# A change to a kernel

A Trainium2 kernel in raw Bass. Each change is traced through the code before it is run; then its result is given, and at the end why.

## The inputs

From the reference program:

~~~python
D_MODEL = 1024
BATCH = 1
SEQ = 512
DEPTH = 1
PLE_DIM = 256
M_HEADS = 4
M_HEAD_DIM = 128
M_WIDTH = M_HEADS * M_HEAD_DIM
M_CHUNK = 64
A_HEADS = 8
A_KV_GROUPS = 2
A_HEAD_DIM = 64
A_WIDTH = A_HEADS * A_HEAD_DIM
KV_WIDTH = A_KV_GROUPS * A_HEAD_DIM
CMP_BLOCK = 32
CMP_STRIDE = 16
CMP_HIDDEN = 128
SEL_BLOCK = 64
N_SELECT = 16
WINDOW = 512
A_Q_BLOCK = 32
ALIBI_MAX = 8.0
MIX_WIDTH = M_WIDTH + A_WIDTH
IN_WIDTH = 4 * M_WIDTH + 2 * M_HEADS + A_WIDTH + 6 * KV_WIDTH + 3 * A_HEADS
D_FF = 2048
CONV_WIDTH = 3
EPS = 1e-6
NEG = -1e30
BIG = 1e30
DEPTH_2 = 2
GRID_W = 64
N_META = 16
HEAD_DIM = 64
ATTN_HEADS = 8
ATTN_KV_HEADS = 2
ATTN_GROUP = ATTN_HEADS // ATTN_KV_HEADS
ATTN_WIDTH = ATTN_HEADS * HEAD_DIM
ATTN_KV_WIDTH = ATTN_KV_HEADS * HEAD_DIM
NA_HEADS = 8
NA_WIDTH = NA_HEADS * HEAD_DIM
NA_KH_MAX = 8
NA_KW = 16
Q_BLOCK = 128
ROPE_THETA = 10000.0
IN_COLS = ATTN_WIDTH * 2 + ATTN_KV_WIDTH * 2 + NA_WIDTH * 4 + D_MODEL * 2
_drawn_inputs = setup_inputs
def setup_inputs(seed=0):
    out = dict(first_inputs(seed))
    for name, value in second_inputs(seed + 1).items():
        if name != "x":
            out[name + "_2"] = value
    return out
def setup_inputs(seed=0):
    import zlib
    import numpy as np
    out = dict(_drawn_inputs(seed))
    spreads = {}
    factors = {'mlstm_norm_g': 3.014,
     'cmp_pos_k': 8.0,
     'cmp_pos_v': 8.0,
     'conv_b': 6.287,
     'ple_norm_g': 7.346,
     'norm_g_2': 6.982,
     'q_norm_g_2': 8.0,
     'k_norm_g_2': 8.0,
     'na_rpb_2': 8.0}
    for name, (base, spread) in spreads.items():
        noise = np.random.default_rng([zlib.crc32(name.encode()), seed]).standard_normal(out[name].shape)
        drawn = base * np.exp(spread * noise) if base else spread * noise
        out[name] = __import__('jax').numpy.asarray(drawn.astype(out[name].dtype))
    for name, factor in factors.items():
        out[name] = (out[name] * factor).astype(out[name].dtype)
    return out
~~~

## The kernel

This version passes the check below. Parts that the changes do not touch are left out, as marked.

~~~python
import math
from contextlib import ExitStack
import concourse.bass as bass
import numpy as np
from concourse import mybir
F32, F32R, BF16 = mybir.dt.float32, mybir.dt.float32r, mybir.dt.bfloat16
ALU, ACT, AX = mybir.AluOpType, mybir.ActivationFunctionType, mybir.AxisListType
P = 128
S, D = 512, 1024
KT, TT = D // P, S // P
EPS, NEG = 1e-6, -1e30
PLE, FF = 256, 2048
MH, MD = 4, 128
AH, AG, AD = 8, 2, 64
NH = 8
CB, CS, CH = 32, 16, 128
NC = (S - CB) // CS + 1
MW, AW, KW = MH * MD, AH * AD, AG * AD
Z_MQ, Z_MK, Z_MV, Z_MO = 0, MW, 2 * MW, 3 * MW
Z_MI = 4 * MW
Z_AQ = Z_MI + 2 * MH
Z_KC = Z_AQ + AW
Z_VC, Z_KS, Z_VS, Z_KX, Z_VX = (Z_KC + i * KW for i in range(1, 6))
Z_AG = Z_KC + 6 * KW
FOUR_ROWS = 4 * 4 * S
META = 16
T2 = S + META
HALF = T2 // 2
ROW = 576
GW, ROWS = 64, S // 64
NAW = 16
QB = P // ROWS
C_QA, C_KA, C_VA, C_ZA = 0, 512, 640, 768
# ... lines 34 to 39 stand in the diff
    dist = (S - P) + q[:, None] - np.arange(S)[None, :]
    out["ndist"] = np.where(dist >= 0, -dist, NEG)
    head = (q[:, None] // AD) * (AH // AG) + np.arange(AH // AG)[None, :]
    out["qscale"] = AD ** -0.5 * 2.0 ** (head + 1.0)
    out["later"] = np.where(q[None, :] >= q[:, None], 0.0, NEG)
    t = (np.arange(TT)[None, :] * P + q[:, None])[:, :, None, None]
    end = np.arange(32)[None, None, None, :] * CS + CB - 1
    slope = (2.0 ** -(np.arange(AH) + 1.0))[None, None, :, None]
    ok = (end <= t) & (np.arange(32) < NC)
    out["cbias"] = np.where(ok, -slope * (t - end), NEG) + 0 * slope
    out["cvalid"] = (ok + 0 * end)[:, :, 0, :]
    out["hsel"] = (q[:, None] // AD == np.arange(2)[None, :])
    blk = q[:, None] // META
    out["own_pair"] = (blk % 2 * 4 + blk // 2 == np.arange(AH)[None, :])
    out["own_head"] = (blk == np.arange(AH)[None, :])
    out["spread"] = ((q[:, None] % 64 == q[None, :] % META) & (q[:, None] % 64 < META))
    inv = (np.float32(10000.0) ** (-np.arange(0, 32, 2, dtype=np.float32) / np.float32(32))).astype(np.float32)
    n = np.arange(S)
    row = np.concatenate([n % ROWS, np.zeros(META, int)]).astype(np.float32)
    col = np.concatenate([n // ROWS, np.zeros(META, int)]).astype(np.float32)
    ang = np.concatenate([row[None] * inv[:, None]] * 2 + [col[None] * inv[:, None]] * 2)
    out["cos"] = np.tile(np.cos(ang), (2, 1))
    out["sin"] = np.tile(np.sin(ang), (2, 1)) * np.where(q[:, None] % 32 < 16, -1.0, 1.0)
    cc, jj = (q // ROWS)[:, None], (np.arange(2 * P) // ROWS)[None, :]
    for name, b in (("na_first", 0), ("na_inner", 1), ("na_last", GW // QB - 1)):
        c, j = QB * b + cc, QB * b - 8 + jj
        start = np.clip(c - NAW // 2, 0, GW - NAW)
        out[name] = np.where((j >= start) & (j < start + NAW), 0.0, NEG)
    sel = np.zeros((P, MH, P))
    for h in range(MH):
        sel[h, h] = 1.0
    out["pick"] = sel
    return {k: np.asarray(v, np.float32).reshape(P, -1) for k, v in out.items()}
PARAMS = [("ln1", 8), ("ln2", 8), ("ple", 8), ("fin1", 8), ("conv_w", 48), ("conv_b", 16), ("mnorm", 4),
          ("pe_k", 32), ("pe_v", 32), ("gate_b", 2), ("norm_a", 8), ("norm_b", 8), ("fin2", 8),
          ("qg_a", 1), ("qg_b", 1), ("kg_a", 1), ("kg_b", 1)]
def offsets(pairs):
    at, out = 0, {}
    for name, n in pairs:
        out[name] = (at, n)
        at += n
    return out, at
class Tally:
    def step(self, *operands, **options):
        return self
    matmul = transpose = activation = dma_start = then_inc = wait_ge = memset = step
    tensor_tensor = tensor_scalar = scalar_tensor_tensor = tensor_copy = reciprocal = step
    stream_shuffle = reduce_max = reduce_sum = tensor_tensor_scan = tensor_tensor_reduce = step
# ... lines 88 to 93 left out
    def wait_ge(self, sem, value):
        if self.passed.get(sem.name, 0) < value:
            self.e.wait_ge(sem, value)
            self.passed[sem.name] = value
# ... lines 98 to 113 left out
    def at(self, *event):
        return self.sem, self.value[event] if self.counted else self.value.get(event, self.step)
# ... lines 116 to 120 left out
    def at(self, *event):
        for s in self.signals:
            if s.has(*event):
                return s.at(*event)
        assert not self.signals[0].counted, event
        return self.signals[0].at(*event)
# ... lines 127 to 141 left out
def program(nc, A):
    ctx = ExitStack()
    with ctx:
        def semaphore(name):
            return ctx.enter_context(nc.semaphore(name))
        PE, AC, DV, PO, SP = queues = [Queue(e, n) for e, n in (
            (nc.tensor, "pe"), (nc.scalar, "act"), (nc.vector, "dve"), (nc.gpsimd, "pool"), (nc.sync, "sp"))]
# ... lines 149 to 168 left out
        def place(name, shape, dt, at):
            t = nc.alloc_sbuf_tensor_at(name, shape, dt, offset=at)
            n = 2 if dt == BF16 else 4
            return t, at + n * math.prod(shape[1:]) + (-n * math.prod(shape[1:])) % 64
# ... lines 173 to 191 left out
        ident, ones = fixed("identity", [P, P]), fixed("ones", [P, P])
# ... lines 193 to 207 left out
        bank = ctx.enter_context(nc.psum_tensor("bank", [P, 8, 512], F32))
        x_rows, _ = place("x_rows", [P, TT, D], F32, g_at)
        c = R
        mqT, c = place("mq", [P, MH, S], F32, c)
        mkT, c = place("mk", [P, MH, S], F32, c)
        mv, c = place("mv", [P, TT, MH, MD + 1], F32, c)
        mo, c = place("mo_gate", [P, TT, MW], F32, c)
        g4, c = place("gate_rows", [MH, 5, S], F32, c)
        ag_rows, _ = place("branch_gate_rows", [P, S], F32, c)
        negM, c = place("neg_M", [P, S], F32, c)
        decay, c = place("decay", [P, 2, S], F32, c)
        WT, c = place("mlstm_weights", [P, 2, TT, S], F32, c)
        assert c <= R_END, c
        row_1, pieces_1 = WT[:, :, TT - 1, 0:S // 2], [WT[:, i, TT - 1, 0:S // 2] for i in range(2)]
        gr = {n: g4[:, i, :] for i, n in enumerate(("f", "a", "b", "i", "m"))}
        c = g_at
        aqT, c = place("aq", [P, 4, S], F32, c)
        kvT, c = place("kv", [P, 4, S], F32, c)
        vs, c = place("vs", [P, 2, TT, KW], F32, c)
        ag, c = place("ag", [P, TT, 3 * AH], F32, c)
        col4, c = place("gate_columns", [P, 3, TT, MH], F32, c)
        msq, c = place("m_square", [P, 2, TT, MH], F32, c)
        late, c = place("later", [P, P], F32, c)
        pick, c = place("pick", [P, MH, P], F32, c)
        den, c = place("mlstm_den", [P, 4], F32, c)
        diag0, c = place("diag0", [P, 2, P], F32, c)
        msq_of, c = place("square_scratch", [P, P], F32, c)
        ndist, c = place("distance", [P, S], F32, c)
        cb, c = place("cmp_bias", [P, TT, AH * 32], F32, c)
        cv, c = place("cmp_valid", [P, TT, 32], F32, c)
        cw2, c = place("cmp_w2", [P, 2, 2 * AD], F32, c)
        assert c <= g_end, c - g_at
        vT, _ = place("v_features", [P, S], F32, work_at)
        c = work_at
        block, c = place("cmp_blocks", [P, CB // 2, 2 * NC], F32, c)
        hid, c = place("cmp_hidden", [P, 4, 32], F32, c)
        assert c <= R
        nsa_at = R + 3 * FOUR_ROWS + 4 * TT * MH * (MD + 1)
        a_sum, c = place("a_features", [P, 4, S], F32, R)
        sc_s, pr_s, pt_s = ([[None] * 2 for _ in range(2)] for _ in range(3))
        pr_at, pt_at, sc_at = c, R + 2 * FOUR_ROWS, work_at
        for n in range(2):
            for g in range(2):
                pr_s[n][g], pr_at = place(f"probs{n}_{g}", [P, S], F32, pr_at)
                pt_s[n][g], pt_at = place(f"probsT{n}_{g}", [P, TT, P], F32, pt_at)
                sc_s[n][g], sc_at = place(f"scores{n}_{g}", [P, S], F32, sc_at)
        assert pr_at <= R + 2 * FOUR_ROWS and pt_at <= nsa_at - FOUR_ROWS and sc_at <= R
        nstat, c = place("softmax_stats", [P, 6, 3, AH], F32, nsa_at)
        part, c = place("branch_part", [P, 512], F32, c)
        m_rows = [None, None]
        for n in range(2):
# ... lines 259 to 265 stand in the diff
        masks, after_masks = place("na_masks", [P, 3, 2 * P], F32, c)
        mask_at = R_END - 3 * 2 * 2 * P - 2 * P
        mask_at -= mask_at % 64
        maskb, c = place("na_mask16", [P, 3, 2 * P], BF16, mask_at)
        idb, _ = place("ident16", [P, P], BF16, c)
        c = R
        NB = 3
        conv, acc_, th = [None] * NB, [None] * NB, [None] * NB
        for n in range(NB):
            conv[n], c = place(f"conv_in{n}", [P, S + 2], F32, c)
            acc_[n], c = place(f"conv_out{n}", [P, S], F32, c)
            th[n], c = place(f"conv_tanh{n}", [P, S], F32, c)
        gate, c = place("ple_gate", [P, 4, S], F32, c)
        row_2, c = place("norm_row", [P, S], F32, c)
        assert c <= nsa_at
        A_hi, c = place("a_hi", [P, 4, S], F32R, after_masks)
        A_lo, c = place("a_lo", [P, 4, S], F32R, c)
        assert wide_end <= after_masks
        for n in range(2):
            n_factor[n], c = place(f"branch_factor{n}", [P, 4, P], F32, c)
        assert c <= R_END, (c, R_END)
        pp, c = place("p_projected", [P, KT, S], F32, after_masks)
        gain_sq = [None, None]
        for n in range(2):
            gain_sq[n], c = place(f"gained_squares{n}", [P, S], F32, c)
        assert c <= mask_at
        acc_g = tmp
        class Layer:
            pass
        layers, g_at_of = [], (h_at, g_at)
        for l in range(2):
            y, L = Layer(), "ab"[l]
            layers.append(y)
            y.L, y.last, y.n_out = L, l == 1, S if l == 1 else T2
            y.oa_hi, c = place(f"oa_hi_{L}", [P, 4, ROW], F32R, g_at if y.last else h_at)
            y.oa_lo, c = place(f"oa_lo_{L}", [P, 4, ROW], F32R, c)
            ob_at = c
            y.ob_hi, c = place(f"ob_hi_{L}", [P, 4, ROW], F32R, c)
            y.ob_lo, c = place(f"ob_lo_{L}", [P, 4, ROW], F32R, c)
            y.vb, c = place(f"vb_{L}", [P, 5, NH * AD], F32, ob_at)
            npt2_at = c
            y.cos, near_wide_at = place(f"cos_{L}", [P, T2], F32, c)
            y.sin, c = place(f"sin_{L}", [P, T2], F32, near_wide_at)
            y.v_own, c = place(f"v_own_{L}", [P, NH * AD], F32, c)
            assert c <= (g_end if y.last else g_at)
            y.q_hi, y.q_lo = [place(f"q_{n}_{L}", [P, 4, ROW], F32R, g_at_of[l] + 16 * ROW * i)[0]
                              for i, n in enumerate(("hi", "lo"))]
            y.qT, c = place(f"q_{L}", [P, 4, T2], F32, R)
            y.kT, c = place(f"k_{L}", [P, T2], F32, c)
# ... lines 315 to 348 left out
            wide, wide_end = place(f"inverse_{L}", [P, NH * AD], F32, gpt_end)
            near_wide, _ = place(f"near_inverse_{L}", [P, NH * AD], F32, near_wide_at)
            y.wide = {"g": wide, "n": near_wide}
# ... lines 352 to 429 left out
        product = signal(PE, "product")
# ... lines 431 to 724 left out
        def dv_diag(name, pieces, root=1):
            n = TT // len(pieces)
            for i, piece in enumerate(pieces):
                ins = DV.e.tensor_tensor(piece.rearrange("p (t q) -> p t q", t=n), ident[:, :].unsqueeze(1).broadcast_to([P, n, P]),
                                         var[:, root, n * i:n * i + n].unsqueeze(2).broadcast_to([P, n, P]), ALU.mult)
# ... lines 730 to 751 left out
        def sp_x_in():
            sp_table("ident", ident[:, :], ident_in)
# ... lines 754 to 798 left out
        def pe_x_in():
            for f in range(2):
                for t in range(TT):
                    b = TT * f + t
                    PE.wait_ge(*ident_in.at("ident"))
                    PE.wait_ge(*x_in[t][f].at())
                    for k in range(4):
                        ins = PE.e.transpose(bank[:, b, k * P:(k + 1) * P],
                                             x_rows[:, t, (4 * f + k) * P:(4 * f + k + 1) * P], ident[:, :])
# ... lines 808 to 868 left out
        def pe_gates():
# ... lines 870 to 883 left out
            for t in range(TT):
                ins = PE.e.transpose(bank[:, b, 32 * t:32 * t + 32], ag_rows[64:96, t * P:(t + 1) * P], ident[64:96, 64:96])
            ins.then_inc(*gates_turned())
        def pe_rows():
            PE.wait_ge(*row_step.at("f"))
            b = pe_bank(dense_1, "rows turned")
            for n, name in enumerate(("i", "m")):
                for t in range(TT):
                    ins = PE.e.transpose(bank[:, b, (n * TT + t) * MH:(n * TT + t + 1) * MH],
                                         gr[name][:, t * P:(t + 1) * P], ident[0:MH, 0:MH])
# ... lines 894 to 1030 left out
        def dv_mlstm_steps():
# ... lines 1032 to 1069 left out
            for t in range(TT):
# ... lines 1071 to 1076 left out
                DV.e.tensor_tensor(g, g, msq[:, 0, t, :].unsqueeze(2).broadcast_to([P, MH, MD]), ALU.mult).then_inc(*mo_made(t))
# ... lines 1078 to 1131 left out
        def dv_compress_steps():
            for n in range(2):
# ... lines 1134 to 1138 left out
                for g in range(AG):
                    rows = slice(g * AD, (g + 1) * AD)
                    for odd in range(2):
                        own = slice(odd * AD, (odd + 1) * AD)
                        ins = DV.e.tensor_tensor(block[own, :, g * NC:(g + 1) * NC], bass_windows(kvT[rows, n, odd:]),
                                                 pe[rows, odd::2].unsqueeze(2).broadcast_to([AD, CB // 2, NC]), ALU.add)
# ... lines 1145 to 1173 left out
        def pe_rest_steps():
# ... lines 1175 to 1179 left out
            for n in range(2):
# ... lines 1181 to 1192 left out
                for t in range(TT):
                    ins = PE.e.transpose(bank[:, b, t * P:(t + 1) * P], vT[:, t * P:(t + 1) * P], ident[:, :])
# ... lines 1195 to 1256 left out
        units_n = [u for t in range(TT) for u in [(t, 0, 0)] + [(t, br, j) for br in (1, 2) for j in range(0, 4, per_bank[t])]]
        number_n = {u: i for i, u in enumerate(units_n)}
# ... lines 1259 to 1263 left out
        n_factor_made = signal(AC, "n_factor_made")
        n_valued, n_stat, n_out = signal(PE, "n_valued"), signal(DV, "n_stat"), signal(DV, "n_out")
# ... lines 1266 to 1268 left out
        def is_last(unit):
            t, br, j0 = unit
            return br == 0 or j0 + per_bank[t] == 4
# ... lines 1272 to 1275 left out
        def pe_nsa_score(unit):
# ... lines 1277 to 1279 left out
            if i > 1:
                before = units_n[i - 2]
# ... lines 1282 to 1294 left out
        def dv_nsa_score(unit):
            t, br, j0 = unit
            i, n = number_n[unit], (t + 1) * P
            sc, b = sc_s[i % 2], score_bank(i)
            if i > 1:
                before = units_n[i - 2]
                DV.wait_ge(*(exp_of(before) if before[1] else n_soft.at("p", before[0])))
            DV.wait_ge(*n_scored.at(*unit))
            if t > 1:
                DV.wait_ge(*n_stat.at(t - 2, br, "inverse"))
            if br:
                for jj, g, h in heads_of(unit):
                    cols = slice(jj * n, (jj + 1) * n)
                    DV.e.tensor_tensor_reduce(sc[g][:, cols], bank[:, b + g, cols], ndist[:, S - n:S], -2.0 ** -(h + 1), 3e38,
                                              ALU.add, ALU.min, nstat[:, t % 2, br, h:h + 1]).then_inc(*n_taken(t, br, h))
                return
            for x in range(AH):
                ins = DV.e.scalar_tensor_tensor(sc[0][:, 32 * x:32 * x + 32], bank[:, b + x // 4, x % 4 * 32:x % 4 * 32 + 32],
                                                2.0 ** -(x + 1), cb[:, t, 32 * x:32 * x + 32], ALU.mult, ALU.add)
            ins.then_inc(*n_taken(t, 0, 0))
            s3 = sc[0][:, 0:256].rearrange("p (h n) -> p h n", h=AH)
            DV.wait_ge(*n_taken.at(t, 0, 0))
            DV.e.reduce_max(nstat[:, t % 2, 0, :], s3, AX.X).then_inc(*n_soft("max", t))
            DV.wait_ge(*n_soft.at("max", t))
            DV.e.tensor_tensor(s3, s3, nstat[:, t % 2, 0, :].unsqueeze(2).broadcast_to([P, AH, 32]),
                               ALU.subtract).then_inc(*n_soft("less", t))
            p3 = pr_s[i % 2][0][:, 0:256].rearrange("p (h n) -> p h n", h=AH)
            if i > 1:
                DV.wait_ge(*n_turned.at(i - 2, 0))
            DV.wait_ge(*n_exp.at(t, 0, 0))
            DV.e.reduce_sum(nstat[:, 2 + t % 2, 0, :], s3, AX.X).then_inc(*n_soft("sum", t))
            DV.e.tensor_tensor(p3, s3, cv[:, t, :].unsqueeze(1).broadcast_to([P, AH, 32]), ALU.mult).then_inc(*n_soft("p", t))
        def ac_nsa_score(unit):
            t, br, j0 = unit
            i, n = number_n[unit], (t + 1) * P
            sc = sc_s[i % 2]
            if br == 0:
                AC.wait_ge(*n_soft.at("less", t))
                AC.e.activation(sc[0][:, 0:256], sc[0][:, 0:256], ACT.Exp).then_inc(*n_exp(t, 0, 0))
                return
            for jj, g, h in heads_of(unit):
                cols = slice(jj * n, (jj + 1) * n)
                if i > 1:
                    for side in (g,) if units_n[i - 2][1] else (0, 1):
                        AC.wait_ge(*n_turned.at(i - 2, side))
                AC.wait_ge(*n_taken.at(t, br, h))
                AC.e.activation(pr_s[i % 2][g][:, cols], sc[g][:, cols], ACT.Exp, bias=nstat[:, t % 2, br, h:h + 1], scale=-1.0,
                                accum_out=nstat[:, 2 + t % 2, br, h:h + 1]).then_inc(*n_exp(t, br, h))
        def pe_nsa_factors(unit):
            t, br, j0 = unit
# ... lines 1345 to 1369 stand in the diff
                DV.wait_ge(*n_soft.at("sum", t))
            else:
                DV.wait_ge(*exp_of(unit))
            if t > 1:
                DV.wait_ge(*n_factor_made.at(t - 2, br, "wide"))
            DV.e.reciprocal(nstat[:, 4 + t % 2, br, :], nstat[:, 2 + t % 2, br, :]).then_inc(*n_stat(t, br, "inverse"))
            DV.wait_ge(*n_stat.at(t, br, "inverse"))
            DV.e.tensor_tensor(nstat[:, 4 + t % 2, br, :], nstat[:, 4 + t % 2, br, :], ag[:, t, :].rearrange("p (h b) -> p b h", b=3)[:, br, :],
                               ALU.mult).then_inc(*n_stat(t, br, "gated"))
        def ac_a_high(t):
            tile = slice(t * P, (t + 1) * P)
            AC.wait_ge(*n_out.at(t, 2, "added"))
            AC.e.activation(A_hi[:, :, tile], a_sum[:, :, tile], ACT.Copy).then_inc(*h_high("a", t))
        def pe_nsa_turn(unit):
            t, br, j0 = unit
            i = number_n[unit]
            pr = pr_s[i % 2]
            factors = i > 0 and is_last(units_n[i - 1])
            if factors:
# ... lines 1389 to 1395 stand in the diff
                    PE.wait_ge(*n_soft.at("p", t))
                    for x in range(4):
                        ins = PE.e.transpose(bank[0:32, 4 + g, x * P:(x + 1) * P], pr[0][:, (4 * g + x) * 32:(4 * g + x + 1) * 32],
                                             ident[:, :])
                else:
                    for jj in range(per_bank[t]):
                        PE.wait_ge(*n_exp.at(t, br, 4 * g + j0 + jj))
                        for k in range(t + 1):
                            cols = slice((jj * (t + 1) + k) * P, (jj * (t + 1) + k + 1) * P)
                            ins = PE.e.transpose(bank[:, 4 + g, cols], pr[g][:, cols], ident[:, :])
                ins.then_inc(*n_turned(i, g))
        def flip(unit, g):
            t, br, j0 = unit
            n = per_bank[t] * (t + 1) if br else TT
            rows = slice(0, P if br else NC)
            return pt_s[number_n[unit] % 2][g][rows, 0:n, :].rearrange("p t q -> p (t q)"), bank[rows, 4 + g, 0:n * P]
        def exped_with(i):
            return [u for u in units_n[i + (i > 0):i + 2] if is_last(u)]
# ... lines 1414 to 1428 stand in the diff
                if ready != units_n[0]:
                    ac_nsa_wide(ready)
# ... lines 1431 to 1436 stand in the diff
                DV.wait_ge(*n_valued.at(i - 2))
            DV.wait_ge(*n_turned.at(i, 1))
            DV.e.tensor_copy(dst, src).then_inc(*n_flip_d(i, 1))
        def pe_nsa_value(unit):
            t, br, j0 = unit
            i, o = number_n[unit], 3 * t + br
            pt = pt_s[i % 2]
            if unit == units_n[-1]:
                pe_nsa_factors(unit)
            if j0 == 0 and o:
                PE.wait_ge(*n_out.at(*divmod(o - 1, 3), "out"))
            for g in range(2):
                PE.wait_ge(*n_flip.at(i, g))
            for jj in range(per_bank[t] if br else 4):
                cols = slice((j0 + jj) * P, (j0 + jj + 1) * P)
                for k in range(t + 1 if br else 1):
                    for g in range(2):
                        rows = slice(g * AD, (g + 1) * AD)
                        if br:
                            ins = PE.e.matmul(bank[rows, 1, cols], vs[:, br - 1, k, rows], pt[g][:, jj * (t + 1) + k, :],
                                              start=k == 0, stop=k == t)
                        else:
                            ins = PE.e.matmul(bank[rows, 1, cols], vcn[0:NC, rows], pt[g][0:NC, jj, :], start=True, stop=True)
# ... lines 1460 to 1467 stand in the diff
            t, br, j0 = unit
# ... lines 1469 to 1475 stand in the diff
            total, of_branch = a_sum[:, :, t * P:(t + 1) * P], part[:, :].rearrange("p (j q) -> p j q", j=4)
            DV.e.tensor_tensor(of_branch if br else total, bank[:, 1, :].rearrange("p (j q) -> p j q", j=4),
                               n_factor[o % 2][:, :, :], ALU.mult).then_inc(*n_out(t, br, "out"))
            if br:
                DV.wait_ge(*n_out.at(t, br, "out"))
                DV.e.tensor_tensor(total, total, of_branch, ALU.add).then_inc(*n_out(t, br, "added"))
        def pe_mlstm_out_steps():
            for k in range(4):
                b = pe_bank(dense_n, "m feat", k)
                for t in range(TT):
                    ins = PE.e.transpose(bank[:, b, t * P:(t + 1) * P], mo[:, t, k * P:(k + 1) * P], ident[:, :])
                ins.then_inc(*product("m feat", k))
                yield
            yield from pe_residual_steps(dense_n, "mix m", h_of("m"), 4, S)
        def ac_mlstm_out_steps():
            for k in range(4):
                if k > 1:
                    AC.wait_ge(*h_high.at("m", k - 2))
                    AC.wait_ge(*h_low.at("m", k - 2))
                ac_copy(m_rows[k % 2][:, :], bank[:, bank_of["m feat", k], :], ("m feat", k), param("mnorm", k))
                AC.wait_ge(*evac_a.at("m feat", k))
                AC.e.activation(H_hi[:, k, 0:S], m_rows[k % 2][:, :], ACT.Copy).then_inc(*h_high("m", k))
                yield
            yield from ac_residual_steps("mix m", S)
        def dv_mlstm_out_steps():
            for k in range(4):
                yield
            yield from dv_residual_steps("mix m", S)
        def po_mlstm_out():
            for k in range(4):
                PO.wait_ge(*evac_a.at("m feat", k))
                PO.wait_ge(*h_high.at("m", k))
                PO.e.tensor_tensor(H_lo[:, k, 0:S], m_rows[k % 2][:, :], H_hi[:, k, 0:S].bitcast(F32),
                                   ALU.subtract).then_inc(*h_low_p("m", k))
        def a_low(engine, t):
            tile = slice(t * P, (t + 1) * P)
            engine.wait_ge(*h_high.at("a", t))
            return engine.e.tensor_tensor(A_lo[:, :, tile], a_sum[:, :, tile], A_hi[:, :, tile].bitcast(F32), ALU.subtract)
        def pe_nsa():
            fence(PE, "mlstm")
            fill = pe_mlstm_out_steps()
            filled(units_n, first_steps(fill, 11), 11, pe_nsa_score, pe_nsa_turn, pe_nsa_value, apart=True)
            for t, br, j0 in units_n[-2:]:
                PE.wait_ge(*n_taken.at(t, br, heads_of((t, br, j0))[-1][2]))
            drain(fill)
            PE.close("nsa")
        def nsa_steps(fill, value, *stages_):
            given = 0
            for step in range(len(units_n) + 3):
                for stage_, behind in stages_:
                    if 0 <= step - behind < len(units_n):
                        stage_(units_n[step - behind])
                if step > 2:
                    value(units_n[step - 3])
                while given < 11 * min(step, len(units_n)) // len(units_n):
                    next(fill)
                    given += 1
        def ac_nsa():
            fence(AC, "mlstm")
            fill = ac_mlstm_out_steps()
            nsa_steps(fill, ac_nsa_value, (ac_nsa_turn, 2), (ac_nsa_score, 0), (ac_nsa_widen, 2))
            ac_a_high(TT - 1)
            drain(fill)
            AC.close("nsa")
        def dv_nsa():
            fence(DV, "mlstm")
            fill = dv_mlstm_out_steps()
            nsa_steps(fill, dv_nsa_value, (dv_nsa_score, 0), (dv_nsa_turn, 2))
            a_low(DV, TT - 1).then_inc(*h_low_d("a", TT - 1))
            drain(fill)
            DV.close("nsa")
        def po_nsa():
            fence(PO, "mlstm")
            po_mlstm_out()
            for t in range(TT - 1):
                a_low(PO, t).then_inc(*h_low_p("a", t))
            PO.close("nsa")
        A_in = A_hi, A_lo, lambda k: (h_low_p.at("a", TT - 2), h_low_d.at("a", TT - 1))
# ... lines 1554 to 1560 stand in the diff
        def ac_mix_out():
            fence(AC, "nsa")
            drain(ac_residual_steps("ln2", S, gain="ln2", squares=True))
            AC.close("mix_out")
        def dv_mix_out():
            fence(DV, "nsa")
            drain(dv_residual_steps("ln2", S, gain="ln2", squares=True))
            DV.close("mix_out")
        p_in, masks_in, conv_zero = landing("p_in"), landing("masks_in"), signal(PO, "conv_zero")
        g_conv, g_step, g_tanh = signal(AC, "g_conv"), signal(DV, "g_step"), signal(AC, "g_tanh")
        g_high, g_low = signal(AC, "g_high"), signal(DV, "g_low")
        H2 = h_of("ln2")
        def g_of(p_):
            return G_hi, G_lo, lambda k: (g_high.at(KT * p_ + k), g_low.at(KT * p_ + k))
        def sp_ffn():
            sp_fetch(first_unit["ffn"] + RING)
            fence(SP, "nsa")
            SP.e.dma_start(p_rows[:, :, :], A["p"].rearrange("(t q) d -> q t d", q=P)).then_inc(*p_in("p"))
            SP.e.dma_start(meta[:, :], A["meta"][:, :]).then_inc(*p_in("meta"))
            for n, name in enumerate(("na_first", "na_inner", "na_last")):
                sp_table(name, masks[:, n, :], masks_in)
        def pe_ffn():
            for p_ in range(2):
                for c in range(KT * p_, KT * p_ + KT):
                    w = pe_unit()
                    banks = [pe_bank(dense_6, "gate", c), pe_bank(dense_6, "val", c)]
                    pe_features(H2, KT, w, [columns(0)], S, banks[:1]).then_inc(*product("gate", c))
                    if c == 0:
                        pe_sums("ln2", S)
                    pe_features(H2, KT, w, [columns(P)], S, banks[1:]).then_inc(*product("val", c))
                    unit_end[w[2]] = ("val", c)
                    if c == 0:
                        pe_row("ln2", [row_2[:, :]])
                drain(pe_residual_steps(dense_6, "ple" if p_ else "half", g_of(p_), KT, S))
        def ac_ffn():
            fence(AC, "mix_out", [PE])
            ac_row("ln2", [row_2[:, :]])
            def conv_in(c):
                n = c % NB
                if c >= NB:
                    AC.wait_ge(*g_high.at(c - NB))
                    AC.wait_ge(*g_low.at(c - NB))
                AC.wait_ge(*evac_d.at("gate", c))
                AC.e.activation(acc_[n][:, :], conv[n][:, 2:S + 2], ACT.Identity, scale=param("conv_w", 32 + c),
                                bias=param("conv_b", c)).then_inc(*g_conv(c))
            def tanh(c):
                n = c % NB
                AC.wait_ge(*g_step.at(c, 2))
                AC.e.activation(th[n][:, :], acc_[n][:, :], ACT.Tanh, scale=0.5).then_inc(*g_tanh(c))
# ... lines 1610 to 1680 left out
        def po_ffn():
# ... lines 1682 to 1684 left out
            PO.e.tensor_copy(idb[:, :], ident[:, :])
# ... lines 1686 to 1699 left out
        def pe_ple():
            PE.wait_ge(*p_in.at("meta"))
            for q in range(4):
# ... lines 1703 to 1711 left out
                if q == 0:
                    for k in range(2):
                        b = pe_bank(dense_6, "p", k)
                        for t in range(TT):
                            ins = PE.e.transpose(bank[:, b, t * P:(t + 1) * P], p_rows[:, t, k * P:(k + 1) * P], ident[:, :])
                        ins.then_inc(*product("p", k))
                    PE.wait_ge(*mean_made.at("ple"))
                    for k in range(KT):
                        ins = PE.e.transpose(bank[:, 7, k * META:(k + 1) * META], meta[:, k * P:(k + 1) * P],
                                             ident[0:META, 0:META])
# ... lines 1722 to 1913 left out
        def pe_z_steps(l, half_):
            y, act = layers[l], h_of("norm_" + layers[l].L)
            for a in range(2):
                w = pe_unit()
                for jj in range(2):
                    key = ("z", l, half_, 2 * a + jj)
                    b = pe_bank(dense_l[l], *key)
                    pe_features(act, KT, w, [columns(jj * P)], y.n_out, [b]).then_inc(*product(*key))
# ... lines 1922 to 1925 left out
        def ac_z_steps(l, half_):
            y = layers[l]
            n = y.n_out
# ... lines 1929 to 1937 left out
        def dv_z_steps(l, half_):
            y = layers[l]
            n = y.n_out
# ... lines 1941 to 2023 left out
        def dv_rope(l, r, dst):
# ... lines 2025 to 2029 left out
            DV.e.stream_shuffle(y.rsin[:, :], gained_r[n][:, :], SWAP).then_inc(*rope_step(l, r, 0))
# ... lines 2031 to 2036 left out
        def dv_keys(l):
# ... lines 2038 to 2042 left out
            DV.e.scalar_tensor_tensor(y.ks[:, 0, 0:TT, :], bank[:, 7, 0:2 * TT].rearrange("p (t g) -> p t g", t=TT), 1.0 / AD,
                                      var[:, 7, 0:TT].unsqueeze(2).broadcast_to([P, TT, 2]), ALU.mult, ALU.add)
# ... lines 2045 to 2061 left out
        def pe_values(l):
# ... lines 2063 to 2065 left out
            for t in range(TT):
                PE.e.transpose(bank[:, b4, t * P:(t + 1) * P], y.z[:, 1, t * P:(t + 1) * P], ident[:, :])
            PE.e.transpose(bank[0:META, b4 + 1, 0:P], y.z[:, 1, S:T2], ident[:, :]).then_inc(*product("va", l))
        def dv_scaled_keys(l):
# ... lines 2070 to 2073 left out
            DV.e.tensor_copy(kw.rearrange("p t (g d) -> p t g d", g=2), y.ks[:, 1, 0:TT, :].unsqueeze(3).broadcast_to([P, TT, 2, AD]))
            DV.e.tensor_copy(y.z[:, 0, P:2 * P].rearrange("p (g d) -> p g d", g=2),
                             y.ks[:, 1, TT, :].unsqueeze(2).broadcast_to([P, 2, AD])).then_inc(*k_wide(l))
# ... lines 2077 to 2100 left out
        def pe_scaled_keys(l):
# ... lines 2102 to 2104 left out
            for t in range(TT):
                PE.e.transpose(bank[:, b4, t * P:(t + 1) * P], y.z[:, t, 0:P], ident[:, :])
            PE.e.transpose(bank[:, b4 + 1, 0:META], y.z[0:META, 0, P:2 * P], ident[0:META, 0:META]).then_inc(*product("kscale", l))
        def dv_queries(l, j):
# ... lines 2109 to 2118 left out
            if j % 2:
                cols = slice(2 * j - 2, 2 * j + 2)
                DV.wait_ge(*q_summed.at(l, j + 1))
                DV.e.tensor_tensor(y.rs[:, 0, 0:TT, cols],
                                   bank[:, 7, 16:16 + TT * AH].rearrange("p (t x) -> p t x", t=TT)[:, :, cols],
                                   var[:, 6, 0:TT].unsqueeze(2).broadcast_to([P, TT, 4]), ALU.add).then_inc(*q_mean(l, j))
# ... lines 2125 to 2238 left out
        def dv_layer_row(l):
# ... lines 2240 to 2246 left out
            DV.e.tensor_scalar(y.row[0:META, S:T2], ident[0:META, 0:META], var[0:META, 1, TT:TT + 1], None, ALU.mult)
# ... lines 2248 to 2256 left out
        def dv_qkv(l, fill):
# ... lines 2258 to 2277 left out
            for g in range(2):
                ins = DV.e.tensor_tensor(y.v_own[:, :].rearrange("p (j g d) -> p g j d", j=4, g=2)[:, g, :, :],
                                         bank[:, b, g * AD:(g + 1) * AD].unsqueeze(1).broadcast_to([P, 4, AD]),
                                         own_pair[:, 4 * g:4 * g + 4].unsqueeze(2).broadcast_to([P, 4, AD]), ALU.mult)
# ... lines 2282 to 2335 left out
        def dv_meta_probs(l, ph, t, qn, scale=None):
            y = layers[l]
            st, pm_, sm = y.stat[0:qn, t % 2, :, :], y.pm[t % 2], meta_view(t, qn)
            if scale is not None:
                DV.e.tensor_tensor(pm_[0:qn, :, :], sm, scale.unsqueeze(2).broadcast_to([qn, AH, META]),
# ... lines 2341 to 2343 left out
            DV.e.tensor_tensor(pm_[0:qn, :, :], sm, st[:, 1, :].unsqueeze(2).broadcast_to([qn, AH, META]),
# ... lines 2345 to 2351 left out
        def pe_meta_turn(l, ph, t, qn):
            at = 2 * P + t % 2 * P
            PE.wait_ge(*m_exp.at(l, ph, t))
            PE.e.transpose(bank[:, 7, at:at + qn], layers[l].pm[t % 2][0:qn, :, :].rearrange("p x m -> p (x m)"),
                           ident[0:qn, 0:qn]).then_inc(*m_turned(l, ph, t))
# ... lines 2357 to 2371 left out
        def dv_tile_out(l, ph, t, qn, first, dst):
# ... lines 2373 to 2385 left out
            if first:
                ins = DV.e.tensor_tensor(dst.rearrange("p (h d) -> p h d", h=AH),
                                         bank[0:qn, 6, 0:NH * AD].rearrange("p (h d) -> p h d", h=AH),
                                         src.unsqueeze(2).broadcast_to([qn, AH, AD]), ALU.mult)
# ... lines 2390 to 2409 left out
        def pe_inverse(l, ph, t):
            for j in range(4):
                PE.wait_ge(*inverse_wide.at(l, ph, t))
                ins = PE.e.transpose(bank[:, 4, j * P:(j + 1) * P], layers[l].wide[ph][:, j * P:(j + 1) * P], ident[:, :])
            ins.then_inc(*product("inverse", l, ph, t))
        def ac_inverse(l, ph, t):
# ... lines 2416 to 2418 left out
            AC.e.activation(layers[l].wide[ph][:, :].rearrange("p (x d) -> p x d", x=AH),
                            layers[l].stat[:, t % 2, 5, :].unsqueeze(2).broadcast_to([P, AH, AD]), ACT.Copy).then_inc(*inverse_wide(l, ph, t))
# ... lines 2421 to 2425 left out
        def pe_gqa(l, fill):
# ... lines 2427 to 2454 left out
            def turn(item):
# ... lines 2456 to 2462 left out
                for k in range(TT):
                    ins = PE.e.transpose(bank[:, 4 + i % 2, k * P:(k + 1) * P], y.gpr[i % 3][:, k * P:(k + 1) * P], ident[:, :])
# ... lines 2465 to 2603 left out
        def pe_meta_queries(l, fill):
# ... lines 2605 to 2617 left out
            for k in range(TT):
                PE.e.transpose(bank[:, 4, k * P:(k + 1) * P], y.gpr[n % 3][:, k * P:(k + 1) * P], ident[:, :])
            PE.e.transpose(bank[0:META, 7, P:2 * P], y.pm[0][:, 0, :], ident[:, :]).then_inc(*mq_turned(l))
# ... lines 2621 to 2628 left out
            PE.e.transpose(bank[:, 5, 0:P], y.gpt[(n + 1) % 3][:, 0, :], ident[:, :]).then_inc(*product("meta rows", l))
# ... lines 2630 to 2680 left out
        def ac_gated_features(l, after):
            y, n = layers[l], layers[l].n_out
# ... lines 2683 to 2686 left out
        def dv_gated_features(l, after):
            y, n = layers[l], layers[l].n_out
# ... lines 2689 to 2704 left out
        def po_gated_features(l):
            y, n = layers[l], layers[l].n_out
# ... lines 2707 to 2729 left out
        def dv_near_meta(l):
            y = layers[l]
            DV.wait_ge(*product.at("meta features", l))
# ... lines 2733 to 2735 left out
        def ac_near_high(l, k):
            y, n = layers[l], layers[l].n_out
# ... lines 2738 to 2741 left out
        def dv_near_low(l, k):
            y, n = layers[l], layers[l].n_out
# ... lines 2744 to 2757 left out
        def pe_na(l, fill):
# ... lines 2759 to 2767 left out
            def score(item):
# ... lines 2769 to 2780 left out
                for view in views:
                    PE.e.matmul(view, idb[:, :], maskb[:, which, m0:m0 + kn].unsqueeze(1).broadcast_to([P, 2, kn]), start=True,
# ... lines 2783 to 2791 left out
            def turn(item):
# ... lines 2793 to 2799 left out
                for r, (p0, pn, _) in enumerate(bands[t]):
                    for n in range(2):
                        at = (2 * r + n) * P
                        ins = PE.e.transpose(bank[0:pn, 4 + i % 2, at:at + P], y.npr[i % 4][:, n, p0:p0 + pn], ident[:, :])
# ... lines 2804 to 2833 left out
            if not y.last:
# ... lines 2835 to 2841 left out
                for k in range(4):
                    ins = PE.e.transpose(bank[:, 7, k * META:(k + 1) * META], y.ometa[:, k * P:(k + 1) * P], ident[0:META, 0:META])
                ins.then_inc(*product("meta features", l))
# ... lines 2845 to 2850 left out
        def near_read(l):
            return product.at("tile", l, "n", TT - 1) if layers[l].last else product.at("meta features", l)
# ... lines 2853 to 2903 left out
        def dv_na(l, fill):
# ... lines 2905 to 2909 left out
            DV.e.tensor_tensor(y.v_own[:, :].rearrange("p (h d) -> p h d", h=NH), bank[:, 6, :].rearrange("p (h d) -> p h d", h=NH),
                               own_head.unsqueeze(2).broadcast_to([P, NH, AD]), ALU.mult).then_inc(*evac_d("vown2", l))
# ... lines 2912 to 2992 left out
        def pe_mixed_steps(l):
# ... lines 2994 to 2997 left out
            for q in range(4):
                for kind, kts in (("mg", KT), ("mo", 4)):
                    for which in range(2):
                        act = act_h if kind == "mg" else act_o[which]
                        w = pe_unit()
                        for j in range(2):
# ... lines 3004 to 3006 left out
                            pe_features(act, kts, w, [columns(j * P)], y.n_out, [b]).then_inc(*product(*key))
# ... lines 3008 to 3011 left out
        def ac_mixed_steps(l):
            y = layers[l]
            n = y.n_out
# ... lines 3015 to 3033 left out
        def dv_mixed_steps(l):
            y = layers[l]
            n = y.n_out
# ... lines 3037 to 3066 left out
        def pe_mixed(l, mix):
            y = layers[l]
            drain(mix)
            for k, _ in enumerate(pe_residual_steps(dense_m[l], mixed_after(l), mixed_of(l), KT, y.n_out)):
# ... lines 3071 to 3073 left out
        def ac_mixed(l, mix):
# ... lines 3075 to 3077 left out
            drain(ac_residual_steps(mixed_after(l), y.n_out, gain=None if y.last else "norm_b", squares=True,
                                    after=ac_gained if y.last else None))
            AC.close(("mixed", l))
        def dv_mixed(l, mix):
# ... lines 3082 to 3093 left out
            drain(dv_residual_steps(mixed_after(l), y.n_out, gain=None if y.last else "norm_b", squares=True,
# ... lines 3095 to 3101 left out
        def pe_rows_out(f, ks, tiles):
            for t in tiles:
# ... lines 3104 to 3109 left out
                for k in ks:
                    PE.wait_ge(*gained.at(k))
                    ins = PE.e.transpose(bank[:, b, k % 4 * P:(k % 4 + 1) * P], Y[:, k, t * P:(t + 1) * P], ident[:, :])
# ... lines 3113 to 3231 left out
def kernel(**inputs):
# ... lines 3233 to 3261 left out
    w_o_attn = f["w_o_attn_2"].reshape(2, AG, 4, AD, D).transpose(0, 2, 1, 3, 4).reshape(2, AW, D)
    w_out = f["w_out"][0]
    w_out = _np.concatenate([w_out[:MW], w_out[MW:].reshape(AG, 4, AD, D).transpose(1, 0, 2, 3).reshape(AW, D)])
# ... lines 3265 to 3280 left out
~~~

## The check

Each version is built for the chip and then run in the instruction-level simulator with its race detector on. The run must end, and the outputs must be finite and agree with the reference within bounds. A version can fail by a data race, a semaphore race, a deadlock, NaN or inf, wrong values, a read of memory that it has not written, or a refusal by the build. The simulator fills memory that was never written with NaN and refuses most reads of bytes that still belong to an earlier tile.

## Change 1, to the kernel above

~~~diff
--- before.py
+++ after.py
@@ -34,6 +34,7 @@
 C_QB, C_KB, C_VB, C_ZB, C_GA, C_GB = 1280, 1792, 2304, 2816, 3328, 4352
 DCP = 2 * NAW - 1 + 16
 SWAP = [(i + 16) % 32 for i in range(32)]
+LANE = [[j] * 32 for j in range(4)]
 def constants():
     q = np.arange(P)
     out = {"ident": np.eye(P)}
@@ -259,7 +260,7 @@
             m_rows[n], c = place(f"m_features{n}", [P, S], F32, c)
         n_wide, n_factor = [None, None], [None, None]
         for n in range(2):
-            n_wide[n], c = place(f"branch_inverse{n}", [P, AW], F32, c)
+            n_wide[n], c = place(f"branch_inverse{n}", [P, P], F32, c)
         wide_end = c
         p_rows, c = place("p_rows", [P, TT, PLE], F32, nsa_at)
         meta, c = place("meta_rows", [META, D], F32, c)
@@ -1345,25 +1346,25 @@
             wide = n_wide[(3 * t + br) % 2]
             PE.wait_ge(*n_flip.at(number_n[unit], 0))
             PE.wait_ge(*n_factor_made.at(t, br, "wide"))
-            for j in range(4):
-                ins = PE.e.transpose(bank[:, 4, j * P:(j + 1) * P], wide[:, j * P:(j + 1) * P], ident[:, :])
-            ins.then_inc(*product("n factors", t, br))
+            PE.e.transpose(bank[:, 4, 0:P], wide[:, :], ident[:, :]).then_inc(*product("n factors", t, br))
         def ac_nsa_wide(unit):
             t, br, j0 = unit
             n = 3 * t + br
             if n > 1:
                 AC.wait_ge(*product.at("n factors", *divmod(n - 2, 3)))
             AC.wait_ge(*n_stat.at(t, br, "gated"))
-            AC.e.activation(n_wide[n % 2][:, :].rearrange("p (j g d) -> p g j d", j=4, g=2),
-                            nstat[:, 4 + t % 2, br, :].rearrange("p (g j) -> p g j", g=2).unsqueeze(3).broadcast_to([P, 2, 4, AD]),
+            AC.e.activation(n_wide[n % 2][:, :].rearrange("p (g r j) -> p g r j", g=2, j=4),
+                            nstat[:, 4 + t % 2, br, :].rearrange("p (g j) -> p g j", g=2).unsqueeze(2).broadcast_to([P, 2, 16, 4]),
                             ACT.Copy).then_inc(*n_factor_made(t, br, "wide"))
-        def ac_nsa_factors(unit):
+        def dv_nsa_factors(unit):
             t, br, j0 = unit
             n = 3 * t + br
             if n > 1:
-                AC.wait_ge(*n_out.at(*divmod(n - 2, 3), "out"))
-            AC.wait_ge(*product.at("n factors", t, br))
-            AC.e.activation(n_factor[n % 2][:, :, :].rearrange("p j q -> p (j q)"), bank[:, 4, :], ACT.Copy).then_inc(*n_factor_made(t, br, "features"))
+                DV.wait_ge(*n_out.at(*divmod(n - 2, 3), "out"))
+            DV.wait_ge(*product.at("n factors", t, br))
+            for j in range(4):
+                ins = DV.e.stream_shuffle(n_factor[n % 2][:, j, :], bank[:, 4, 0:P], LANE[j])
+            ins.then_inc(*n_stat(t, br, "features"))
         def dv_nsa_inverse(unit):
             t, br, j0 = unit
             if br == 0:
@@ -1389,7 +1390,7 @@
                 pe_nsa_factors(units_n[i - 1])
             for g in (1, 0) if factors else (0, 1):
                 if factors and g == 0:
-                    PE.wait_ge(*n_factor_made.at(*units_n[i - 1][:2], "features"))
+                    PE.wait_ge(*n_stat.at(*units_n[i - 1][:2], "features"))
                 elif i:
                     PE.wait_ge(*n_flip.at(i - 1, g))
                 if br == 0:
@@ -1414,15 +1415,12 @@
         def ac_nsa_turn(unit):
             i = number_n[unit]
             dst, src = flip(unit, 0)
-            if i > 1 and is_last(units_n[i - 1]):
-                ac_nsa_factors(units_n[i - 1])
             if i > 1:
                 AC.wait_ge(*n_valued.at(i - 2))
             AC.wait_ge(*n_turned.at(i, 0))
             AC.e.activation(dst, src, ACT.Copy).then_inc(*n_flip_a(i, 0))
             if i == 0:
                 ac_nsa_wide(unit)
-                ac_nsa_factors(unit)
         def ac_nsa_widen(unit):
             i = number_n[unit]
             for ready in exped_with(i):
@@ -1431,6 +1429,8 @@
         def dv_nsa_turn(unit):
             i = number_n[unit]
             dst, src = flip(unit, 1)
+            if i > 0 and is_last(units_n[i - 1]):
+                dv_nsa_factors(units_n[i - 1])
             for ready in exped_with(i):
                 dv_nsa_inverse(ready)
             if i > 1:
@@ -1460,8 +1460,6 @@
             ins.then_inc(*n_valued(i))
         def ac_nsa_value(unit):
             i = number_n[unit]
-            if unit == units_n[-1]:
-                ac_nsa_factors(unit)
             if i and units_n[i - 1][1] == 2 and is_last(units_n[i - 1]):
                 ac_a_high(units_n[i - 1][0])
         def dv_nsa_value(unit):
@@ -1469,7 +1467,9 @@
             i, o = number_n[unit], 3 * t + br
             if not is_last(unit):
                 return
-            DV.wait_ge(*n_factor_made.at(t, br, "features"))
+            if unit == units_n[-1]:
+                dv_nsa_factors(unit)
+            DV.wait_ge(*n_stat.at(t, br, "features"))
             DV.wait_ge(*n_valued.at(i))
             if br == 2 or br and t:
                 DV.wait_ge(*n_out.at(*((t, 1) if br == 2 else (t - 1, 2)), "added"))
@@ -1554,7 +1554,7 @@
         def pe_mix_out():
             PE.wait_ge(*x_added.at("mix m", KT - 2))
             PE.wait_ge(*n_flip.at(len(units_n) - 1, 1))
-            PE.wait_ge(*n_factor_made.at(TT - 1, 2, "features"))
+            PE.wait_ge(*n_stat.at(TT - 1, 2, "features"))
             PE.wait_ge(*n_out.at(TT - 1, 2, "out"))
             drain(pe_residual_steps(dense_6, "ln2", A_in, 4, S))
             PE.close("mix_out")
~~~

### Trace

1. The diff in order.
   - `LANE` is new: four 32-entry lists, list j filled with j.
   - `n_wide` shrinks from [P, AW] to [P, P], which lowers `wide_end`.
   - `pe_nsa_factors` makes one transpose into bank 4, columns 0:128, instead of four over 0:512.
   - `ac_nsa_wide` writes layout (g r j), r = 16.
   - `ac_nsa_factors` becomes `dv_nsa_factors`: four `stream_shuffle` from bank 4 to `n_factor`, signalling `n_stat(t, br, "features")`.
   - `pe_nsa_turn` waits on that event before g = 0.
   - `ac_nsa_turn` loses both factor calls.
   - `dv_nsa_turn` gains one at its head.
   - `ac_nsa_value` loses its call for the last unit; `dv_nsa_value` gains it and waits on `n_stat`.
   - `pe_mix_out` waits on `n_stat`.

2. Values. Does the new layout give the old factors? Column c of `n_wide` is 64g + 4r + j and holds the factor of head 4g + j. After the transpose it is partition c of bank 4. Within a quadrant of 32 the row number is 4(r mod 8) + j, so row j holds head 4g + j, with quadrants 0 and 1 for g = 0 and 2 and 3 for g = 1. `LANE[j]` spreads row j over its quadrant. Partition p of `n_factor[:, j, :]` therefore gets head 4(p // 64) + j, which is what `"p (j g d) -> p g j d"` gave before. The values agree.

3. Operand legality. The source of the activation goes [P,2,4] to [P,2,1,4] to [P,2,16,4], and the output is [P,2,16,4]; they match. The shuffle reads F32 PSUM and writes F32 SBUF on VectorE. The Trainium skill's VectorE tier table lists STREAM_SHUFFLE with a PSUM operand at 1×, and its GPSIMD page says the shuffle can broadcast. Each shuffle has one tensor input, so the two-input quadrant hang does not apply. `LANE` stands at module level beside `SWAP`.

4. Space. `n_wide` only shrinks; `p_rows` starts from `nsa_at`, not from `wide_end`. All 128 columns of `n_wide` are written before the transpose, so bank 4, columns 0:128, is fully written before the shuffles. No unwritten read shows here.

5. Coverage of the factors. With one bank holding 512 columns, `per_bank[0]` is 4 (its defining line is left out, but `flip` uses `per_bank[t] * (t + 1)` slices of TT = 4). So `units_n` begins 0:(0,0,0), 1:(0,1,0), 2:(0,2,0), 3:(1,0,0). For unit k that is last in its branch, DVE makes the factors in turn(k+1). In `nsa_steps` that is step k+3, where value(k) follows the stages, so factors precede their use. The final unit takes them in `dv_nsa_value`. None is missed or doubled.

6. Reuse of `n_factor[n % 2]`: `DV.wait_ge(*n_out.at(*divmod(n - 2, 3), "out"))` waits for the completed reader of the same slot. For unit 0, n = 0 and there is no wait. Reuse of `n_wide` still rests on the product of n - 2. Both close.

7. Bank 4 between the shuffles and the next transposes. The g = 0 transposes write bank 4, and PE waits on `n_stat.at(*units_n[i - 1][:2], "features")` first. The increment is on the last of four in-order shuffles. That orders the bank, but it makes PE wait on DVE where it waited on ACT before. Does DVE reach that increment without needing PE's later work?

8. Order on the two queues. DVE gets stages `(dv_nsa_score, 0), (dv_nsa_turn, 2)`, score first:
   - step 0: score(0)
   - step 1: score(1)
   - step 2: score(2), turn(0)
   - step 3: score(3), turn(1), value(0)

   ACT had `(ac_nsa_turn, 2), (ac_nsa_score, 0)`, turn first, so the old factors call stood before the score of that step (and unit 0's call stood in turn(0)). The move therefore places factors behind a score.

9. Step 3 on DVE: score(3) is unit (1,0,0), br = 0, i = 3. It waits on exp of unit 1, on `n_scored(3)`, takes the scores, reduces and subtracts. Then comes `if i > 1: DV.wait_ge(*n_turned.at(i - 2, 0))`, that is `n_turned.at(1, 0)`, before `p3` is written into `pr_s[1][0]`.

10. Who gives `n_turned(1, 0)`? Only `pe_nsa_turn` of unit 1. There i = 1, `is_last(units_n[0])` is true because br == 0, so `factors` is true. PE calls `pe_nsa_factors(units_n[0])`, takes g = 1, then for g = 0 executes the wait on `n_stat.at(0, 0, "features")` before the transposes that raise `n_turned(1, 0)`.

11. Who gives `n_stat(0, 0, "features")`? Only `dv_nsa_factors(units_n[0])`, called at the head of `dv_nsa_turn(unit 1)`, which is in step 3 after score(3) has been issued. The queue is in order, so it stands behind the wait of step 9. The cycle is: DVE score(3) waits for PE turn(1) g = 0, which waits for DVE turn(1), which is behind DVE score(3).

12. Could an earlier wait have passed the value, so that `Queue.wait_ge` drops it? Before step 3 DVE has waited only on `n_turned.at(0, 1)`, from turn(0); `n_turned(1, 0)` comes later in PE order. Is another producer possible? The diff removes all three ACT calls and no other `"features"` increment is printed. The cycle needs nothing from `filled`, whose body is left out.

13. Was the old code free of this? ACT made the factors for unit 0 in its turn(0) with `ac_nsa_factors(unit)`. It waited only on the product PE issues at the start of turn(1), so PE reached g = 0 and DVE score(3) was released. The cycle comes with the change. It would recur at each later br = 0 unit, for instance (2,0,0), where unit i - 3 is the last of branch 1 only if branch 2 occupies two units. For t = 1 it does, so i - 3 is (1,1,2) and is last.

14. Remaining places: `pe_mix_out` waits for an event made in the final `dv_nsa_value`, which is sound by itself but is never reached. `ac_nsa_value` still runs `ac_a_high` alone, with its own wait.

15. Weighing: arithmetic, shapes, space and bank ordering hold. The cycle of steps 9 to 11 is certain on every schedule and is met at the first unit of t = 1, before any output. The forecast is a deadlock.

Verdict before the run: it deadlocks (chance of passing: 3 in 100).

### Result

The version deadlocked.

~~~text
DeadlockException: Deadlock detected!
simulate(): machine quiescent with 42 timeline(s) still parked — deadlock:
  core 0 I-11042: parked on SemWait { wait: SyncWait { sync_type: semaphore, id: 166, ant_name: Some("n_turned"), wait_mode: sem_ge_imm, wait_value: Some(4), wait_reg: None }, receive_overhead_ns: 8 }
  core 0 I-13146: parked on SemWait { wait: SyncWait { sync_type: semaphore, id: 166, ant_name: Some("n_turned"), wait_mode: sem_ge_imm, wait_value: Some(4), wait_reg: None }, receive_overhead_ns: 11 }
  core 0 I-1452: parked on SemWait { wait: SyncWait { sync_type: semaphore, id: 171, ant_name: Some("n_stat"), wait_mode: sem_ge_imm, wait_value: Some(5), wait_reg: None }, receive_overhead_ns: 29 }
[cut]
~~~

## Trying a fix

Steps 9 to 11 found this cycle. `n_turned` 4 is (1, 0), after (0, 0), (0, 1), (1, 1); `n_stat` 5 is `"features"` of (0, 0), after two inverse and gated pairs. The cut message names no engines. The factors must precede that step's score on DVE, as they did on ACT.

~~~diff
--- before.py
+++ after.py
@@ -1427,9 +1427,11 @@
                 if ready != units_n[0]:
                     ac_nsa_wide(ready)
+        def dv_nsa_spread(unit):
+            i = number_n[unit]
+            if i > 0 and is_last(units_n[i - 1]):
+                dv_nsa_factors(units_n[i - 1])
         def dv_nsa_turn(unit):
             i = number_n[unit]
             dst, src = flip(unit, 1)
-            if i > 0 and is_last(units_n[i - 1]):
-                dv_nsa_factors(units_n[i - 1])
             for ready in exped_with(i):
                 dv_nsa_inverse(ready)
@@ -1541,5 +1543,5 @@
             fence(DV, "mlstm")
             fill = dv_mlstm_out_steps()
-            nsa_steps(fill, dv_nsa_value, (dv_nsa_score, 0), (dv_nsa_turn, 2))
+            nsa_steps(fill, dv_nsa_value, (dv_nsa_spread, 2), (dv_nsa_score, 0), (dv_nsa_turn, 2))
             a_low(DV, TT - 1).then_inc(*h_low_d("a", TT - 1))
             drain(fill)
~~~

For unit k the shuffles now open DVE step k+3. Their product needs the flip and widened factors of unit k, whose DVE inputs come by step k+2, so score(k+3) no longer stands in the cycle. The slot's `n_out` event is also earlier. The remaining risk is the left-out order in `filled`, should PE need a later `n_taken` before that product, and a shuffle fault that the deadlock hid. Both look small. Chance of passing: 87 in 100.

The patched version passed the check.

The run confirms that making the factors at the head of the DVE step removes the cycle and that no second fault was hidden; `filled`, whose body is left out, raised no obstacle. The patched version was not run on a chip. The patch cures the fault and keeps every part of the change. Where the unit three before is the last of its branch, the DVE score now stands behind the wait for PE's `"n factors"` product.

## Why change 1 failed

VectorE's queue is strict FIFO, as the Trainium skill's PSUM page states, so a wait in `dv_nsa_score` holds back everything that the code issues behind it. In the kernel before the change, ACT made this factor in its turn(0), free of the DVE score. A chip would hang too (not run).

The trace in hindsight. The forecast was right, and by the true cause: steps 9 to 11 decided it. Step 13 is false where it says the cycle "would recur at each later br = 0 unit". It holds for (2,0,0), unit 8, since unit 5 is (1,1,2) and last. For (3,0,0), unit 17, the unit concerned is 14, (2,2,1), which is not last, so no such cycle arises there. These counts, like step 5's, rest on `per_bank`, whose definition is left out; it is inferred as 4, 2, 1, 1. The pass of the patched version supports steps 2, 3 and 7 on values, operands and bank order in the simulator. The trace named no second fault, and the run showed none.

To carry over. When work moves to another in-order engine queue, list every wait issued ahead of its new place and check that none needs, through any chain of other engines, the event this work raises. Run the first iteration where the stages overlap by hand.
